# A change to a kernel

A Trainium2 kernel in raw Bass. Each change is traced through the code before it is run; then its result is given, and at the end why.

## The inputs

From the reference program:

~~~python
D_MODEL = 1024
BATCH = 1
SEQ = 256
DEPTH = 2
N_MEM = 256
ATT_GROUPS = ((128, 1), (512, 4), (2048, 16))
N_ATT_GROUPS = len(ATT_GROUPS)
ATT_HEADS = 4
ATT_HEAD_DIM = 128
ATT_WIDTH = ATT_HEADS * ATT_HEAD_DIM
Q_BLOCK = 128
HGRN_EXPAND = 128
HGRN_WIDTH = D_MODEL
HGRN_HEADS = HGRN_WIDTH // HGRN_EXPAND
HGRN_CHUNK = 64
D_FF = 2816
X_HEADS = 4
X_HEAD_DIM = D_MODEL // X_HEADS
ROPE_THETA = 10000.0
EPS = 1e-6
IN_SIZES = (N_ATT_GROUPS * ATT_WIDTH,) * 3 + (HGRN_WIDTH,) * 4 + (D_MODEL,) * 2
N_IN = sum(IN_SIZES)
HEAD_DIM = 64
D_MIX = D_MODEL
N_HEADS_A = 4
N_HEADS_B = 4
N_HEADS_C = D_MIX // HEAD_DIM - N_HEADS_A - N_HEADS_B
ROPE_DIM = HEAD_DIM // 4
ROPE_THETA_2 = 500000.0
MOBA_BLOCK = 256
MOBA_TOPK = 3
DSA_TOPK = 256
IDX_HEADS = 8
IDX_DIM = 64
N_MOD = 9
RMS_EPS = 1e-6
NEG = -1e30
D_IN = sum(SPLIT_SIZES)
_drawn_inputs = setup_inputs
def setup_inputs(seed=0):
    out = dict(first_inputs(seed))
    for name, value in second_inputs(seed + 1).items():
        if name != "x":
            out[name + "_2"] = value
    return out
def setup_inputs(seed=0):
    import zlib
    import numpy as np
    out = dict(_drawn_inputs(seed))
    spreads = {}
    factors = {'ffn1_norm': 3.086,
     'hgrn_head_norm': 4.608,
     'xattn_norm': 8.0,
     'mem_norm': 7.478,
     'ffn2_norm': 3.87,
     'qk_g_2': 8.0,
     'out_g_2': 4.01}
    for name, (base, spread) in spreads.items():
        noise = np.random.default_rng([zlib.crc32(name.encode()), seed]).standard_normal(out[name].shape)
        drawn = base * np.exp(spread * noise) if base else spread * noise
        out[name] = __import__('jax').numpy.asarray(drawn.astype(out[name].dtype))
    for name, factor in factors.items():
        out[name] = (out[name] * factor).astype(out[name].dtype)
    return out
~~~

## The kernel

This version passes the check below. Parts that the changes do not touch are left out, as marked.

~~~python
from contextlib import ExitStack
import numpy as np
import concourse.bass as bass
from concourse import mybir
F32 = mybir.dt.float32
F32R = mybir.dt.float32r
BF16 = mybir.dt.bfloat16
I32 = mybir.dt.int32
U8 = mybir.dt.uint8
ACT = mybir.ActivationFunctionType
ALU = mybir.AluOpType
AX = mybir.AxisListType
P = 128
T = 256
# ... lines 15 to 17 left out
D_FF = 2816
CHUNKS = D_FF // T
EPS = 1e-6
GROUPS = ((128, 1), (512, 4), (2048, 16))
NG = len(GROUPS)
HEADS = 4
DH = 128
HG = 8
XHD = 256
NEG = -1e30
PICKED = -3e38
RING = 4
HIGHS = 3
TILE = 2048
FFN_TILES = 3 * CHUNKS
TWO_PI = 2 * np.pi
FFN_A = 0
MIX = FFN_A + FFN_TILES
M_F, M_Q, M_I = MIX, MIX + 4, MIX + 8
M_QK, M_V = MIX + 12, MIX + 24
M_OG, M_GA, M_GB = MIX + 30, MIX + 34, MIX + 38
M_YB, M_YA = MIX + 42, MIX + 46
# ... lines 40 to 47 stand in the diff
HA, HB, HC = 4, 4, 8
IDX = 8
ROPE_DIM = 16
TOPK = min(256, T // 4)
ADA_TILES = 9 * D // T
PER_FFN = CHUNKS
ADA_SLOTS = 4 * DEPTH * PER_FFN
MODS = 9 * KD
FFN_C = 0
Z_QI = FFN_C + FFN_TILES
Z_KI = Z_QI + 2
Z_B = Z_KI + 1
Z_A = Z_B + 2
Z_V = Z_A + 2
Z_C = Z_V + 4
Z_O = Z_C + 4
FFN_D = Z_O + 4
TILES_2 = FFN_D + FFN_TILES
USES_1 = [(TILES_1 - j + RING - 1) // RING for j in range(RING)]
USES_2 = [(TILES_2 - j + RING - 1) // RING for j in range(RING)]
V1_FFN1, V1_MIX, V1_HEAD, V1_X, V1_MEM, V1_FFN2 = (KD * i for i in range(6))
# ... lines 69 to 96 left out
def program(nc, x_t, mem_t, pos, stream, ada, vec, con, lmask, out):
    with ExitStack() as ctx:
# ... lines 99 to 110 left out
        qk = sb("qk", [P, 24, T])
        val = sb("val", [P, 2, NG * HEADS * DH])
        hq_at = (nc.sbuf_base + 31) // 32 * 32
        hq = sb("hq", [P, KD, T])
        hk = sb("hk", [P, KD, T])
# ... lines 116 to 121 left out
        e_buf = [sb("e0", [P, KD, T]), sb("e1", [P, KD, T])]
# ... lines 123 to 131 left out
        mem_hi = at("mem_hi", [P, KD, T], qk_at + KD * T * 4, F32R)
        mem_lo = at("mem_lo", [P, KD, T], qk_at + 2 * KD * T * 4, F32R)
        o_hi = at("o_hi", [P, KD, T], hq_at, F32R)
        o_lo = at("o_lo", [P, KD, T], hi_at, F32R)
        att_hi = at("att_hi", [P, HEADS, T], hb_at, F32R)
        att_lo = at("att_lo", [P, HEADS, T], hb_at + HEADS * T * 4, F32R)
# ... lines 138 to 159 left out
        ada_odd = val[:].rearrange("p a v -> p (a v)")[:, PER_FFN * T:(PER_FFN + 1) * T]
        ada_acc = val[:].rearrange("p a v -> p (a v)")[:, 0:PER_FFN * T].rearrange("p (u n) -> p u n", n=T)
# ... lines 162 to 169 left out
        for name in (
            "dve_chain", "act_chain", "pool_chain", "w_hi_ready", "w_lo_ready", "merged_hi", "mem_hi_ready", "att_hi_ready", "o_hi_ready", "silu_done", "hidden_step", "prod_done", "x_ready", "sq_ready",
            "ss_ready", "var_ready", "rstd_ready", "h_ready", "evac_done", "forget_exp", "forget_ready", "log_ready",
# ... lines 173 to 175 left out
            "att_ready", "yb_used", "ya_used", "merged", "mem_ready", "store", "load", "vec_ready",
# ... lines 177 to 183 left out
        S = type("S", (), s)
# ... lines 185 to 189 left out
                before = l * (16 * USES_2[j]) + 16 * (DEPTH * USES_1[j] + p // RING + 1)
            eng.wait_ge(loaded[j], before)
        def high(act, l, block, p):
            if p >= (TILES_1, TILES_2)[block - 1]:
                return
            if p >= HIGHS:
                act.wait_ge(S.tile_done, p - HIGHS + 1)
            slot_wait(act, l, block, p)
            nc.scalar.activation(w_hi[:, p % HIGHS, :], ring[:, p % RING, :], ACT.Copy).then_inc(S.w_hi_ready, 1)
        def low(dve, block, p):
            if p >= (TILES_1, TILES_2)[block - 1]:
                return
            dve.wait_ge(S.w_hi_ready, p + 1)
            nc.vector.tensor_tensor(ring_lo[:, p % RING, :], ring[:, p % RING, :],
                                    w_hi[:, p % HIGHS, :].bitcast(F32), ALU.subtract).then_inc(S.w_lo_ready, 1)
        def triple(out, w, x, start, stop, group=False):
            for n, (a, b) in enumerate(((w[0], x[0]), (w[0], x[1]), (w[1], x[0]))):
                mm = nc.tensor.matmul(out, a, b, start=start and n == 0, stop=stop and n == 2,
                                      skip_group_check=group)
            return mm
        def weights(p, a, b):
# ... lines 211 to 222 stand in the diff
        def project_tok(pe, p, bank, src):
            pe.wait_ge(S.w_lo_ready, p + 1)
            for t in range(2):
                for k in range(KD):
                    mm = triple(ps[:, bank, t * T:(t + 1) * T], both(src, k, t * P, (t + 1) * P),
                                weights(p, k * T, (k + 1) * T), k == 0, k == KD - 1)
            mm.then_inc(S.tile_done, 1)
        def stream_in(sp, l, tiles, base, last_layer):
            full = tiles // RING
            with sp.Fori(1, full) as g:
                for j in range(RING):
                    sp.wait_ge(S.tile_done, g * RING + (j - RING + 1))
                    sp.dma_start(ring[:, j, :], tile_at(g * RING + l * tiles + (base + j))).then_inc(loaded[j], 16)
            for p in range(full * RING, tiles):
                sp.wait_ge(S.tile_done, p - RING + 1)
                sp.dma_start(ring[:, p % RING, :], tile_at(l * tiles + (base + p))).then_inc(loaded[p % RING], 16)
            def ahead(l):
                for j in range(RING):
                    last = (tiles - 1 - j) // RING * RING + j
                    sp.wait_ge(S.tile_done, last + 1)
                    sp.dma_start(ring[:, j, :], tile_at(l * tiles + (base + tiles + j))).then_inc(loaded[j], 16)
# ... lines 244 to 251 left out
        h2 = (h_hi, h_lo)
        def square(act, x_count, b, src=x):
            if x_count:
                act.wait_ge(S.x_ready, x_count - 3 + b)
            nc.scalar.activation(e_buf[0][:, 2 * b:2 * b + 2, :], src[:, 2 * b:2 * b + 2, :],
# ... lines 257 to 273 left out
        def norm_pe(pe, n, sq):
            for k in range(KD):
                if k % 2 == 0:
                    pe.wait_ge(S.sq_ready, 4 * n + k // 2 + 1)
                mm = nc.tensor.matmul(ps[:, 0, 0:T], ones, sq[:, k, :], start=(k == 0), stop=(k == KD - 1))
            mm.then_inc(S.ss_ready, 1)
# ... lines 280 to 294 left out
        def norm_dve(dve, chain, n, shift=None):
            def scaled(q):
                part = e_buf[1][:, 2 * q:2 * q + 2, :]
                nc.vector.tensor_tensor(part, part, rstd[:].unsqueeze(1).broadcast_to([P, 2, T]),
                                        ALU.mult).then_inc(S.h_scaled, 1)
            def remainder(q):
                dve.wait_ge(S.h_hi_ready, 4 * n + q + 1)
                if shift is None:
                    ins = nc.vector.tensor_tensor(h_lo[:, 2 * q:2 * q + 2, :], e_buf[1][:, 2 * q:2 * q + 2, :],
                                                  h_hi[:, 2 * q:2 * q + 2, :].bitcast(F32), ALU.subtract)
                else:
                    for k in (2 * q, 2 * q + 1):
                        ins = nc.vector.scalar_tensor_tensor(out=h_lo[:, k, :], in0=e_buf[1][:, k, :],
                                                             scalar=shift[:, k:k + 1],
                                                             in1=h_hi[:, k, :].bitcast(F32),
                                                             op0=ALU.add, op1=ALU.subtract)
                ins.then_inc(S.h_ready, 1)
            rstd_dve(dve, chain, n)
            scaled(0)
            scaled(1)
            remainder(0)
            scaled(2)
            remainder(1)
            scaled(3)
            remainder(2)
            remainder(3)
        def ffn_pe(pe, p0, f, n):
            def gate_up(i, t, inputs=None):
                for which, done in ((0, S.silu_done), (1, S.prod_done)):
# ... lines 324 to 327 left out
                    for a in range(2):
                        for k in range(KD):
                            if inputs is not None and which == 0 and a == 0 and k % 2 == 0:
                                pe.wait_ge(S.h_ready, inputs + k // 2 + 1)
                            mm = triple(ps[:, 2 * which + i % 2, a * T:(a + 1) * T],
                                        weights(p0 + t + which, k * T + a * P, k * T + (a + 1) * P),
                                        both(h2, k), k == 0, k == KD - 1)
# ... lines 335 to 348 left out
            gate_up(0, 0, inputs=4 * n)
# ... lines 350 to 426 left out
        def residual(dve, ready, bank, scale, then=None):
            for b in range(4):
                ready(b)
                if isinstance(scale, float):
                    part = x[:, 2 * b:2 * b + 2, :].rearrange("p k t -> p (k t)")
                    nc.vector.scalar_tensor_tensor(out=part, in0=ps[:, bank + b, :], scalar=scale, in1=part,
                                                   op0=ALU.mult, op1=ALU.add).then_inc(S.x_ready, 1)
                else:
                    for k in (2 * b, 2 * b + 1):
                        ins = nc.vector.scalar_tensor_tensor(
                            out=x[:, k, :], in0=ps[:, bank + b, (k % 2) * T:(k % 2 + 1) * T],
# ... lines 438 to 441 left out
        with nc.Block() as block:
# ... lines 443 to 455 left out
            def _(pool):
# ... lines 457 to 459 left out
                nc.gpsimd.memset(val[:], 0.0).then_inc(S.vec_ready, 1)
            @block.tensor
            def _(pe):
                pe.wait_ge(S.con_loaded, 16)
                norm_pe(pe, 0, e_buf[0])
# ... lines 465 to 529 left out
        def one_pe(pe, l):
            norm_pe(pe, 0, e_buf[0])
            ada_pe(pe)
            ffn_pe(pe, FFN_A, 0, 0)
            norm_pe(pe, 1, e_buf[0])
            pe.wait_ge(S.ada_done, PER_FFN)
            ada_pe(pe)
            project(pe, MIX, 0, h2, inputs=4)
            for n in range(1, 12):
                if n >= 3:
                    pe.wait_ge(S.evac_done, n - 2)
                (project_tok if n >= 8 else project)(pe, MIX + n, n % 3, h2)
            def rotate(n):
                pe.wait_ge(S.evac_done, 12 + n + 1)
# ... lines 544 to 547 left out
                nc.tensor.matmul(ps[:, 3, :], C(C_R1, P), qk[:, 2 * n:2 * n + 2, :].rearrange("p k t -> p (k t)"),
                                 start=True, stop=True).then_inc(S.rot_done, 1)
            def level(i):
                if i < LEVELS:
                    pe.wait_ge(S.e_ready, i + 1)
                sta, mov = (e_buf[i % 2], e_buf[i % 2]) if i < LEVELS else (hk, hq)
# ... lines 554 to 568 left out
            for i in range(LEVELS + 1):
                for n in (2 * i, 2 * i + 1):
                    pe.wait_ge(S.evac_done, 12 + n - 2)
                    (project if n < 12 else project_tok)(pe, M_QK + n, (12 + n) % 3, h2)
# ... lines 573 to 577 left out
            def gate_tile(n):
                pe.wait_ge(S.evac_done, 30 + n - 1 if n >= 2 else 30)
                project(pe, M_OG + n, n % 2, h2)
# ... lines 581 to 602 left out
            def scores(hd):
# ... lines 604 to 609 left out
                for g in range(NG):
                    q, k = qk[:, g * HEADS + hd, :], qk[:, (NG + g) * HEADS + hd, :]
# ... lines 612 to 624 left out
            def weigh(hd):
                pe.wait_ge(S.pt_ready, hd + 1)
                if hd >= 1:
                    pe.wait_ge(S.att_ready, hd)
                o = ps[:, 7, (hd % 2) * T:(hd % 2 + 1) * T]
                for g in range(NG):
                    v = slice((g * HEADS + hd) * DH, (g * HEADS + hd + 1) * DH)
                    nc.tensor.matmul(o, val[:, 0, v], prob_t[:, g, 0:T], start=(g == 0), stop=False,
                                     skip_group_check=True)
                    mm = nc.tensor.matmul(o[:, P:T], val[:, 1, v], prob_t[:, g, T:T + P], start=False,
# ... lines 635 to 637 left out
            for hd in range(HEADS):
# ... lines 639 to 647 left out
            pe.wait_ge(S.scores_read, 2 * HEADS)
            weigh(HEADS - 1)
            pe.wait_ge(S.o_ready, 1)
            for b in (0, 1, 2):
                if b == 0:
                    pe.wait_ge(S.pt_ready, HEADS)
                project(pe, M_YB + b, 4 + b, (o_hi, o_lo))
            pe.wait_ge(S.att_ready, HEADS)
            project(pe, M_YB + 3, 7, (o_hi, o_lo))
            pe.wait_ge(S.evac_done, 42)
            for j in range(2):
                p = M_YA + j
                pe.wait_ge(S.w_lo_ready, p + 1)
                for n in range(4):
                    for k in range(HEADS):
                        mm = triple(ps[:, 2 * j + n // 2, (n % 2) * T:(n % 2 + 1) * T],
                                    weights(p, k * 512 + n * P, k * 512 + (n + 1) * P),
                                    both((att_hi, att_lo), k), k == 0, k == HEADS - 1)
                mm.then_inc(S.tile_done, 1)
            pe.wait_ge(S.mem_ready, 1)
            for n in range(2):
                pe.wait_ge(S.yb_used, n + 1)
                project(pe, M_KV0 + n, 4 + n, (mem_hi, mem_lo))
# ... lines 671 to 692 stand in the diff
                        mm = nc.tensor.matmul(ps[:, 4 + hd % 2, t * T:(t + 1) * T],
                                              qk[:, 8 + 2 * hd + k, t * P:(t + 1) * P], qk[:, 2 * hd + k, :],
                                              start=(k == 0), stop=(k == 1))
                mm.then_inc(S.scores_done, 1)
            def x_flip(hd):
                pe.wait_ge(S.probs_ready, HEADS + hd + 1)
                if hd >= 2:
                    pe.wait_ge(S.pt_ready, HEADS + hd - 1)
                for kt in range(2):
                    for t in range(2):
# ... lines 703 to 709 stand in the diff
                    for kt in range(2):
                        c = hd * XHD + dt * P
                        mm = nc.tensor.matmul(ps[:, hd, dt * T:(dt + 1) * T], val[:, kt, c:c + P],
# ... lines 713 to 727 stand in the diff
        def one_act(act, l):
            chain = Chain(act, S.act_chain)
            act.sem_inc(S.silu_done, 2)
            for b in range(4):
                square(act, 0, b)
            high(act, l, 1, FFN_A)
            rstd_act(act, 0)
            split_act(act, 0)
            for j in range(1, HIGHS):
                high(act, l, 1, FFN_A + j)
            ffn_act(act, l, 1, FFN_A, 0)
            act.wait_ge(S.ada_done, PER_FFN - 1)
            for b in range(4):
                square(act, 4, b)
            rstd_act(act, 1)
            split_act(act, 1)
            high(act, l, 1, MIX - 1 + HIGHS)
            def evac(p, out, bank, func=ACT.Copy, scale=1.0):
                act.wait_ge(S.tile_done, p + 1)
                src = ps[:, bank, :]
                if len(out.shape) == 3:
                    src = src.rearrange("p (a t) -> p a t", a=2)
                nc.scalar.activation(out, src, func, scale=scale).then_inc(S.evac_done, 1)
                high(act, l, 1, p + HIGHS)
            for n in range(4):
                evac(M_F + n, hk[:, 2 * n:2 * n + 2, :], n % 3, ACT.Exp, -1.0)
            for n in range(4):
                evac(M_Q + n, hq[:, 2 * n:2 * n + 2, :], (4 + n) % 3, ACT.Copy, P ** -0.5)
            evac(M_I, hi[:, :, 0:T], 8 % 3)
# ... lines 757 to 759 left out
            for n in range(1, 4):
                evac(M_I + n, hi[:, :, n * T:(n + 1) * T], (8 + n) % 3)
# ... lines 762 to 764 left out
            for i in range(LEVELS + 1):
                if i < LEVELS:
                    decay(i)
                for n in (2 * i, 2 * i + 1):
                    dst = qk[:, 2 * n:2 * n + 2, :] if n < 12 else val[:, :, (n - 12) * T:(n - 11) * T]
                    evac(M_QK + n, dst, (12 + n) % 3)
            def gate(n):
                if n < 4:
                    if n == 0:
                        act.wait_ge(S.e_ready, LEVELS)
                    evac(M_OG + n, hb[:, 2 * n:2 * n + 2, :], n % 2, ACT.Silu)
                else:
# ... lines 777 to 779 left out
                    evac(M_OG + n, buf[:, 2 * (n % 4):2 * (n % 4) + 2, :], n % 2, ACT.Tanh, 0.5)
            gate(0)
            gate(1)
            for g in range(2):
# ... lines 784 to 786 left out
                nc.scalar.activation(hk[:, 4 * g:4 * g + 4, :], part, ACT.Copy)
# ... lines 788 to 812 left out
            for hd in range(HEADS):
# ... lines 814 to 816 left out
                if hd >= 1:
                    weighed(hd - 1)
                if hd < 3:
                    gate(n)
                    n += 1
                flipped(hd)
            weighed(HEADS - 1)
            act.wait_ge(S.vec_ready, 1)
            for k in range(KD):
                ins = nc.scalar.activation(mem_hi[:, k, :], mem[:, k, :], ACT.Copy,
                                           scale=v_now[:, V1_MEM + k:V1_MEM + k + 1])
            ins.then_inc(S.mem_hi_ready, 1)
            for b in range(4):
                act.wait_ge(S.tile_done, M_YB + b + 1)
                high(act, l, 1, M_YB + b + HIGHS)
            for j in range(2):
                act.wait_ge(S.tile_done, M_YA + j + 1)
                high(act, l, 1, M_YA + j + HIGHS)
            for j in range(2):
                act.wait_ge(S.ya_used, 2 + j + 1)
# ... lines 837 to 845 stand in the diff
                act.wait_ge(S.tile_done, M_OUT + b + 1)
# ... lines 847 to 860 stand in the diff
                for t in range(2):
                    ins = nc.scalar.activation(p[:, t * T:(t + 1) * T], p[:, t * T:(t + 1) * T], ACT.Exp,
                                               bias=small[:, 4 * (hd % 2) + t:4 * (hd % 2) + t + 1],
                                               accum_out=small[:, 4 * (hd % 2) + 2 + t:4 * (hd % 2) + 3 + t])
                ins.then_inc(S.exp_ready, 1)
            def x_flipped(hd):
                act.wait_ge(S.pt_done, HEADS + hd + 1)
                if hd >= 2:
                    act.wait_ge(S.pv_done, HEADS + hd - 1)
                pt = prob_t[:].rearrange("p a b -> p (a b)")
                nc.scalar.activation(pt[:, (hd % 2) * 512:(hd % 2 + 1) * 512], ps[:, 6 + hd % 2, :],
                                     ACT.Copy).then_inc(S.pt_ready, 1)
            def x_weighed(hd):
                act.wait_ge(S.pv_done, HEADS + hd + 1)
# ... lines 875 to 886 stand in the diff
                    high(act, l, 1, X_O + b + HIGHS)
                square(act, 12, b)
            rstd_act(act, 3)
            split_act(act, 3)
            high(act, l, 1, FFN_B - 1 + HIGHS)
            ffn_act(act, l, 1, FFN_B, 1)
        def one_dve(dve, l):
            chain = Chain(dve, S.dve_chain)
            dve.sem_inc(S.prod_done, 2)
            chain(nc.vector.tensor_copy(v_now[:, 0:V1_W], vec_sb[:, bass.ds(l * V1_W + VEC_1, V1_W)]))
            chain(nc.vector.tensor_copy(lb_now[:, 1, :], lb[:].rearrange("p l k -> p (l k)")[:, bass.ds(l * KD, KD)]))
            nc.vector.tensor_scalar(lb_now[:, 0, :], lb_now[:, 1, :], -1.0, 1.0, ALU.mult, ALU.add)
            nc.vector.memset(small[:, 15:16], 0.0).then_inc(S.vec_ready, 1)
            for b in range(4):
                ins = gains(dve, 0, v_now[:, V1_FFN1:V1_FFN1 + KD], b)
            chain(ins)
            low(dve, 1, FFN_A)
            norm_dve(dve, chain, 0)
            for j in range(1, HIGHS):
                low(dve, 1, FFN_A + j)
# ... lines 907 to 910 left out
            norm_dve(dve, chain, 1)
# ... lines 912 to 915 left out
            dve.wait_ge(S.evac_done, 4)
            chain(nc.vector.tensor_scalar(hk[:], hk[:], 1.0, None, ALU.add))
            for hd in range(HG):
                ins = nc.vector.reciprocal(hk[:, hd, :], hk[:, hd, :])
# ... lines 920 to 925 left out
            for hd in range(HG):
                ins = nc.vector.tensor_scalar(hk[:, hd, :], hk[:, hd, :], lb_now[:, 0, hd:hd + 1],
                                              lb_now[:, 1, hd:hd + 1], ALU.mult, ALU.add)
            chain(ins)
            nc.vector.tensor_scalar(hb[:], hk[:], 2.0 ** -64, None, ALU.max).then_inc(S.forget_ready, 1)
            low(dve, 1, M_Q + 3 + HIGHS)
            chain(nc.vector.tensor_scalar(hk[:], hk[:], -1.0, 1.0, ALU.mult, ALU.add))
# ... lines 933 to 939 left out
            def args(i):
# ... lines 941 to 943 left out
                elif i == 0:
                    dve.wait_ge(S.h_ready, 8)
# ... lines 946 to 963 left out
            def factors(i):
                if i == 0:
                    dve.wait_ge(S.evac_done, 8)
# ... lines 967 to 969 left out
                nc.vector.tensor_tensor(lo, lo, halves(hk, half)[0], ALU.mult)
                nc.vector.tensor_tensor(hi_, hi_, halves(hq, half)[1], ALU.mult).then_inc(S.e_ready, 1)
            def gather(i):
                if i == 0:
                    dve.wait_ge(S.a_zeroed, 1)
                for g in range(2):
# ... lines 976 to 979 left out
                    else:
                        src = ps[:, 4 + 2 * g:6 + 2 * g, :].rearrange("p b (a two t) -> p (b a) two t", a=2, two=2)
                        for t in range(2):
                            ins = nc.vector.copy_predicated(
                                a_hg[:, 4 * g:4 * g + 4, 2 * t, :],
                                lm[:, i - 1, :].unsqueeze(1).broadcast_to([P, 4, P]), src[:, :, t, :])
# ... lines 986 to 1012 left out
            hk_flat = hk[:].rearrange("p k t -> p (k t)")
# ... lines 1014 to 1017 left out
            def o_gated():
                dve.wait_ge(S.evac_done, 34)
                for hd in range(HG):
                    ins = nc.vector.scalar_tensor_tensor(out=hk[:, hd, :], in0=hk[:, hd, :],
# ... lines 1022 to 1028 left out
            def o_split():
                chain(nc.vector.tensor_copy(o_hi[:], hk[:]))
                nc.vector.tensor_tensor(o_lo[:], hk[:], o_hi[:].bitcast(F32), ALU.subtract).then_inc(S.o_ready, 1)
            def att_low(hd):
                dve.wait_ge(S.att_hi_ready, hd + 1)
                nc.vector.tensor_tensor(att_lo[:, hd, :], ps[:, 7, (hd % 2) * T:(hd % 2 + 1) * T],
                                        att_hi[:, hd, :].bitcast(F32), ALU.subtract).then_inc(S.att_ready, 1)
            def soften(hd, parts, count, mask, scale, at):
                p = prob[hd % 2]
                dve.wait_ge(S.scores_done, count + 1)
                for src, lo, hi_ in parts:
                    if mask is None:
                        ins = nc.vector.tensor_scalar(p[:, lo:hi_], src, scale, None, ALU.mult)
                    else:
                        ins = nc.vector.scalar_tensor_tensor(out=p[:, lo:hi_], in0=src, scalar=scale,
# ... lines 1044 to 1046 left out
                if mask is None:
                    ins.then_inc(S.scores_read, 1)
                    dve.wait_ge(S.scores_read, 2 * HEADS + hd + 1)
# ... lines 1050 to 1065 left out
            for hd in range(HEADS):
# ... lines 1067 to 1079 left out
            att_low(HEADS - 1)
            dve.wait_ge(S.mem_hi_ready, 1)
            for k in range(KD):
                ins = nc.vector.scalar_tensor_tensor(out=mem_lo[:, k, :], in0=mem[:, k, :],
                                                     scalar=v_now[:, V1_MEM + k:V1_MEM + k + 1],
                                                     in1=mem_hi[:, k, :].bitcast(F32), op0=ALU.mult, op1=ALU.subtract)
            ins.then_inc(S.mem_ready, 1)
            dve.wait_ge(S.evac_done, 42)
            for b in range(4):
                dve.wait_ge(S.tile_done, M_YB + b + 1)
                part = e_buf[0][:, 2 * b:2 * b + 2, :].rearrange("p k t -> p (k t)")
                nc.vector.scalar_tensor_tensor(out=part, in0=part, scalar=1.0, in1=ps[:, 4 + b, :],
                                               op0=ALU.add, op1=ALU.mult).then_inc(S.yb_used, 1)
                low(dve, 1, M_YB + b + HIGHS)
            dve.wait_ge(S.yb_used, 4)
            for j in range(2):
                dve.wait_ge(S.tile_done, M_YA + j + 1)
                part = e_buf[1][:, 4 * j:4 * j + 4, :].rearrange("p k t -> p (k t)")
                nc.vector.scalar_tensor_tensor(out=part, in0=part, scalar=1.0,
                                               in1=ps[:, 2 * j:2 * j + 2, :].rearrange("p b t -> p (b t)"),
                                               op0=ALU.add, op1=ALU.mult).then_inc(S.ya_used, 1)
                dve.wait_ge(S.ya_used, 2 * j + 1)
                nc.vector.tensor_tensor(part, part, e_buf[0][:, 4 * j:4 * j + 4, :].rearrange("p k t -> p (k t)"),
                                        ALU.add).then_inc(S.ya_used, 1)
                low(dve, 1, M_YA + j + HIGHS)
            for j in range(2):
                dve.wait_ge(S.merged_hi, j + 1)
                nc.vector.tensor_tensor(h_lo[:, 4 * j:4 * j + 4, :], e_buf[1][:, 4 * j:4 * j + 4, :],
                                        h_hi[:, 4 * j:4 * j + 4, :].bitcast(F32), ALU.subtract).then_inc(S.merged, 1)
            for n in range(2):
                low(dve, 1, M_KV0 + n + HIGHS)
            residual(dve, one_by_one(dve, M_OUT), 0, 0.5, lambda b: low(dve, 1, M_OUT + b + HIGHS))
# ... lines 1112 to 1123 stand in the diff
                    dve.wait_ge(S.pt_done, HEADS + hd - 1)
                soften(hd, ((ps[:, 4 + hd % 2, :], 0, 2 * T),), HEADS + hd, None, XHD ** -0.5, 4 * (hd % 2))
            def x_low(hd):
                dve.wait_ge(S.att_hi_ready, HEADS + hd + 1)
# ... lines 1128 to 1143 stand in the diff
                    low(dve, 1, X_O + b + HIGHS)
            residual(dve, one_by_one(dve, X_O), 4, 1.0, x_last)
            norm_dve(dve, chain, 3)
            low(dve, 1, FFN_B - 1 + HIGHS)
            ffn_dve(dve, l, 0, 1, FFN_B, 1)
            residual(dve, ffn_banks(dve, FFN_B, 1), 4, 0.5)
        def one_pool(pool, l):
            def free_a(i):
                pool.wait_ge(S.h_ready, 4) if i == 0 else pool.wait_ge(S.ss_ready, 1)
            def free_b(i):
                pool.wait_ge(S.h_ready, 16) if i == 0 else pool.wait_ge(S.ss_ready, 4)
            ada_pool(pool, l, 0, 0, free_a)
            pool.wait_ge(S.h_ready, 8)
            nc.gpsimd.memset(a_hg[:], 0.0).then_inc(S.a_zeroed, 1)
            for n in range(12):
                part = qk[:, 2 * n:2 * n + 2, :]
                pool.wait_ge(S.evac_done, 12 + n + 1)
                if n >= 1:
                    pool.wait_ge(S.rope_done, n)
                nc.gpsimd.tensor_tensor(rope_a[:], part, cos1[:].unsqueeze(1).broadcast_to([P, 2, T]),
                                        ALU.mult).then_inc(S.pool_chain, 1)
# ... lines 1165 to 1186 left out
        with nc.Block() as block:
# ... lines 1188 to 1192 left out
            def _(pe):
                norm_pe(pe, 0, e_buf[0])
# ... lines 1195 to 1207 left out
        fq = qk
# ... lines 1209 to 1218 left out
        hk_pairs, h_hi_pairs, h_lo_pairs = (b[:].rearrange("p (b j) t -> p j b t", b=2) for b in (hk, h_hi, h_lo))
# ... lines 1220 to 1224 left out
        def two_pe(pe, l):
            norm_pe(pe, 0, e_buf[0])
            ada_pe(pe)
            ffn_pe(pe, FFN_C, 0, 0)
            norm_pe(pe, 1, e_buf[0])
            pe.wait_ge(S.ada_done, PER_FFN)
            ada_pe(pe)
            def tile(n):
                p = Z_QI + n
                if n >= 3:
                    pe.wait_ge(S.evac_done, n - 2)
                if n == 5:
                    pe.wait_ge(S.wi_ready, 2)
                if n == 2:
                    pe.wait_ge(S.w_lo_ready, p + 1)
                    for k in range(KD):
                        mm = triple(ps[:, 2, 0:T], weights(p, k * T, k * T + P), both(h2, k), k == 0, k == KD - 1)
                    mm.then_inc(S.tile_done, 1)
                elif 7 <= n < 11:
                    project_tok(pe, p, n % 3, h2)
                else:
                    project(pe, p, n % 3, h2, inputs=4 if n == 0 else None)
# ... lines 1247 to 1252 left out
            def rotate(j):
# ... lines 1254 to 1256 left out
                else:
                    pe.wait_ge(S.evac_done, j + 1)
# ... lines 1259 to 1271 left out
            pe.wait_ge(S.evac_done, 3)
# ... lines 1273 to 1302 left out
            def sticks(c):
                pe.wait_ge(S.evac_done, 15)
# ... lines 1305 to 1329 left out
            def weigh(n, w, v, at, ready, done):
                pe.wait_ge(ready, n + 1)
# ... lines 1332 to 1334 left out
                nc.tensor.matmul(ps[r, 7, at:at + T], val[:, 0, v:v + HD], w[:, 0:T], start=True, stop=False,
                                 skip_group_check=True)
                nc.tensor.matmul(ps[r, 7, at + P:at + T], val[:, 1, v:v + HD], w[:, T:3 * P], start=False, stop=True,
# ... lines 1338 to 1363 left out
            for b in range(4):
                project(pe, Z_O + b, b, h2)
            norm_pe(pe, 2, e_buf[0])
            ffn_pe(pe, FFN_D, 1, 2)
        def two_act(act, l):
# ... lines 1369 to 1384 left out
            def evac(n):
                p = Z_QI + n
                act.wait_ge(S.tile_done, p + 1)
                src = ps[:, n % 3, :].rearrange("p (a t) -> p a t", a=2)
                if n == 2:
                    nc.scalar.activation(fq[:, 4, :], ps[:, 2, 0:T], ACT.Copy).then_inc(S.evac_done, 1)
                elif n < 2:
                    nc.scalar.activation(fq[:, 2 * n:2 * n + 2, :], src, ACT.Copy).then_inc(S.evac_done, 1)
                elif n < 7:
                    at = 5 + 2 * (n - 3)
                    if n == 3:
                        act.wait_ge(S.h_ready, 8)
                    nc.scalar.activation(e_buf[1][:, 2 * (n - 3):2 * (n - 3) + 2, :], src,
                                         ACT.Square).then_inc(S.head_sq, 1)
                    nc.scalar.activation(fq[:, at:at + 2, :], src, ACT.Copy).then_inc(S.evac_done, 1)
                elif n < 11:
                    nc.scalar.activation(val[:, :, (n - 7) * T:(n - 6) * T], src, ACT.Copy).then_inc(S.evac_done, 1)
                else:
                    at = 13 + 2 * (n - 11)
                    nc.scalar.activation(fq[:, at:at + 2, :], src, ACT.Copy).then_inc(S.evac_done, 1)
                high(act, l, 2, p + HIGHS)
# ... lines 1406 to 1412 left out
            for n in range(4):
                evac(n)
# ... lines 1415 to 1420 left out
            for j in range(NORMED, N_ROPE):
                head_rstd(j)
                evac(j + 1)
# ... lines 1424 to 1429 left out
            for n in range(8, 15):
                evac(n)
# ... lines 1432 to 1453 left out
            def pair_out(j):
                act.wait_ge(S.pv_done, 2 * j + 2)
                act.wait_ge(S.o_done, 2 * j + 2)
                src = ps[:, 7, :].rearrange("p (a t) -> p a t", a=2)
                nc.scalar.activation(hk_pairs[:, j, :, :], src, ACT.Copy)
                nc.scalar.activation(e_buf[0][:, 2 * j:2 * j + 2, :], src, ACT.Square).then_inc(S.o_sq, 1)
# ... lines 1460 to 1484 left out
        def two_dve(dve, l):
# ... lines 1486 to 1504 left out
            norm_dve(dve, chain, 0, parts[0])
# ... lines 1506 to 1512 left out
            norm_dve(dve, chain, 1, parts[3])
# ... lines 1514 to 1518 left out
            def rope(j):
                at, n = ropes[j]
                r = HD if n == 1 else P
                if j >= NORMED:
# ... lines 1523 to 1528 left out
                    dve.wait_ge(S.evac_done, j + 1)
# ... lines 1530 to 1548 left out
            for u, (qt, heads) in enumerate(units):
                dve.wait_ge(S.relu_ready, u + 1)
                part = score[:, 0:P] if qt == 0 else score[:, P:3 * P]
                for i, j in enumerate(heads):
                    w = w_idx[:, qt * IDX + j:qt * IDX + j + 1]
                    src = relu[:, u % 4, unit_cols(qt, i)]
                    if j == 0:
                        ins = nc.vector.tensor_scalar(part, src, w, None, ALU.mult)
                    else:
                        ins = nc.vector.scalar_tensor_tensor(out=part, in0=src, scalar=w, in1=part,
# ... lines 1559 to 1623 left out
            def pair_scaled(j):
# ... lines 1625 to 1627 left out
                for b in range(2):
                    k = 4 * b + j
                    ins = nc.vector.scalar_tensor_tensor(out=hk[:, k, :], in0=hk[:, k, :],
# ... lines 1631 to 1654 left out
            norm_dve(dve, chain, 2, parts[6])
# ... lines 1656 to 1658 left out
        def two_pool(pool, l):
            def free_c(i):
                pool.wait_ge(S.h_ready, 4) if i == 0 else pool.wait_ge(S.ss_ready, 1)
            def free_d(i):
                pool.wait_ge(S.h_ready, 12) if i == 0 else pool.wait_ge(S.ss_ready, 3)
            ada_pool(pool, l, 2 * DEPTH * PER_FFN, 0, free_c)
            for j, (at, n) in enumerate(ropes):
# ... lines 1666 to 1669 left out
                else:
                    pool.wait_ge(S.evac_done, j + 1)
# ... lines 1672 to 1747 left out
    v = np.asarray(v)
    return np.moveaxis(v.reshape(*v.shape[:-1], -1, P), -1, 0)
def by_columns(w):
    n = w.shape[1] // T
    return w.reshape(KD, P, n, T).transpose(2, 1, 0, 3).reshape(n, P, TILE)
def by_ffn(gate, up, down):
    g, u = by_columns(gate), by_columns(up)
    d = down.reshape(CHUNKS, 2, P, D).transpose(0, 2, 1, 3).reshape(CHUNKS, P, TILE)
    tiles = [g[0], u[0]]
    for i in range(1, CHUNKS):
        tiles += [g[i], u[i], d[i - 1]]
    return tiles + [d[CHUNKS - 1]]
def layer_one(a, l):
    w = a["w_in"][l]
    aw = NG * HEADS * DH
    q, k, v = w[:, :aw], w[:, aw:2 * aw], w[:, 2 * aw:3 * aw]
    qb, fb, ib, og, ga, gb = (w[:, 3 * aw + i * D:3 * aw + (i + 1) * D] for i in range(6))
    gu = a["ffn1_w_gu"][l]
    tiles = by_ffn(gu[:, :D_FF], gu[:, D_FF:], a["ffn1_w_down"][l])
    for part in (fb, qb, ib, q, k, v, og, ga, gb, a["w_hgrn_branch"][l]):
# ... lines 1768 to 1775 stand in the diff
    return tiles
def layer_two(a, l):
    w = a["w_in_2"][l]
    names = ("qa", "ka", "va", "qb", "kb", "vb", "qi", "ki", "wi", "qc", "kc", "vc")
    sizes = (HA * HD,) * 3 + (HB * HD,) * 3 + (IDX * HD, HD, IDX) + (HC * HD,) * 3
    part, at = {}, 0
    for name, size in zip(names, sizes):
        part[name] = w[:, at:at + size]
        at += size
    ki = np.zeros((D, T), w.dtype)
    ki[:, :HD], ki[:, HD:HD + IDX] = part["ki"], part["wi"]
    tiles = by_ffn(a["ffn_w1_2"][l, 0], a["ffn_w3_2"][l, 0], a["ffn_w2_2"][l, 0])
    for w_ in (part["qi"], ki, part["qb"], part["kb"], part["qa"], part["ka"], part["va"], part["vb"],
               part["vc"], part["qc"], part["kc"]):
        tiles += list(by_columns(w_))
    tiles += list(by_columns(a["w_out_2"][l]))
    tiles += by_ffn(a["ffn_w1_2"][l, 1], a["ffn_w3_2"][l, 1], a["ffn_w2_2"][l, 1])
    assert len(tiles) == TILES_2
    return tiles
def vectors(a):
# ... lines 1796 to 1810 left out
def kernel(**inputs):
    import concourse.bacc as bacc
    from concourse.bass_utils import run_bass_kernel_spmd as run
    a = {k: np.asarray(v) for k, v in inputs.items()}
    tiles = []
    for l in range(DEPTH):
        tiles += layer_one(a, l)
    for l in range(DEPTH):
        tiles += layer_two(a, l)
    con, lm = constants()
    mods = np.zeros((ADA_SLOTS, P, TILE), np.float32)
    for l in range(DEPTH):
        mods[l * ADA_TILES:(l + 1) * ADA_TILES] = by_columns(a["w_ada_2"][l])
    arrays = {
        "x_t": np.ascontiguousarray(a["x"][0].T), "mem_t": np.ascontiguousarray(a["mem"][0].T),
        "pos": np.ascontiguousarray(a["positions"]), "stream": np.stack(tiles), "ada": mods, "vec": vectors(a),
# ... lines 1827 to 1835 left out
~~~

## The check

Each version is built for the chip and then run in the instruction-level simulator with its race detector on. The run must end, and the outputs must be finite and agree with the reference within bounds. A version can fail by a data race, a semaphore race, a deadlock, NaN or inf, wrong values, a read of memory that it has not written, or a refusal by the build. The simulator fills memory that was never written with NaN and refuses most reads of bytes that still belong to an earlier tile.

## Change 1, to the kernel above

~~~diff
--- before.py
+++ after.py
@@ -40,8 +40,9 @@
 M_KV0 = M_YA + 2
 M_OUT = M_KV0 + 2
 M_KV1 = M_OUT + 4
-X_Q = M_KV1 + 6
-X_O = X_Q + 4
+X_Q = M_KV1 + 2
+X_V = X_Q + 4
+X_O = X_V + 4
 FFN_B = X_O + 4
 TILES_1 = FFN_B + FFN_TILES
 HD = 64
@@ -211,12 +212,12 @@
             return w_hi[:, p % HIGHS, a:b], ring_lo[:, p % RING, a:b]
         def both(pair, k, a=0, b=T):
             return pair[0][:, k, a:b], pair[1][:, k, a:b]
-        def project(pe, p, bank, src, inputs=None):
+        def project(pe, p, bank, src, inputs=None, ready=S.h_ready):
             pe.wait_ge(S.w_lo_ready, p + 1)
             for n in range(2):
                 for k in range(KD):
                     if inputs is not None and n == 0 and k % 2 == 0:
-                        pe.wait_ge(S.h_ready, inputs + k // 2 + 1)
+                        pe.wait_ge(ready, inputs + k // 2 + 1)
                     mm = triple(ps[:, bank, n * T:(n + 1) * T], weights(p, k * T + n * P, k * T + (n + 1) * P),
                                 both(src, k), k == 0, k == KD - 1)
             mm.then_inc(S.tile_done, 1)
@@ -671,22 +672,14 @@
             pe.wait_ge(S.merged, 2)
             for b in range(4):
                 project(pe, M_OUT + b, b, h2)
-            for n in range(2, 8):
-                if n < 4:
-                    pe.wait_ge(S.yb_used, n + 1)
-                else:
-                    pe.wait_ge(S.evac_done, 42 + n - 3)
-                if n == 4:
-                    norm_pe(pe, 2, e_buf[0])
-                (project if n < 4 else project_tok)(pe, M_KV1 + n - 2, 4 + n % 4, (mem_hi, mem_lo))
-            project(pe, X_Q, 0, h2, inputs=8)
-            for b in range(1, 4):
-                project(pe, X_Q + b, b, h2)
+            pe.wait_ge(S.yb_used, 3)
+            project(pe, M_KV1, 6, (mem_hi, mem_lo))
+            norm_pe(pe, 2, e_buf[0])
+            pe.wait_ge(S.yb_used, 4)
+            project(pe, M_KV1 + 1, 7, (mem_hi, mem_lo))
             def x_scores(hd):
-                pe.wait_ge(S.evac_done, 50 + hd + 1)
-                if hd < 2:
-                    pe.wait_ge(S.evac_done, 50)
-                else:
+                pe.wait_ge(S.evac_done, 46 + hd + 1)
+                if hd >= 2:
                     pe.wait_ge(S.scores_read, 2 * HEADS + hd - 1)
                 for t in range(2):
                     for k in range(2):
@@ -703,7 +696,11 @@
                         mm = nc.tensor.transpose(ps[:, 6 + hd % 2, kt * T + t * P:kt * T + (t + 1) * P],
                                                  prob[hd % 2][:, t * T + kt * P:t * T + (kt + 1) * P], ident)
                 mm.then_inc(S.pt_done, 1)
+            def x_value(hd):
+                pe.wait_ge(S.evac_done, 46 + hd + 1)
+                project_tok(pe, X_V + hd, hd, (mem_hi, mem_lo))
             def x_weigh(hd):
+                pe.wait_ge(S.evac_done, 50 + hd + 1)
                 pe.wait_ge(S.pt_ready, HEADS + hd + 1)
                 pt = prob_t[:].rearrange("p a b -> p (a b)")
                 for dt in range(2):
@@ -713,15 +710,28 @@
                                               pt[:, (hd % 2) * 512 + kt * T:(hd % 2) * 512 + (kt + 1) * T],
                                               start=(kt == 0), stop=(kt == 1))
                 mm.then_inc(S.pv_done, 1)
+            project(pe, X_Q, 0, h2, inputs=8)
+            project(pe, X_Q + 1, 1, h2)
             x_scores(0)
+            project(pe, X_Q + 2, 2, h2)
             x_scores(1)
-            for hd in range(HEADS):
-                x_flip(hd)
-                if hd + 2 < HEADS:
-                    x_scores(hd + 2)
-                x_weigh(hd)
-            pe.wait_ge(S.att_ready, 2 * HEADS)
-            for b in range(4):
+            x_flip(0)
+            project(pe, X_Q + 3, 3, h2)
+            x_scores(2)
+            x_flip(1)
+            x_value(0)
+            x_scores(3)
+            x_flip(2)
+            x_value(1)
+            x_weigh(0)
+            x_flip(3)
+            x_value(2)
+            x_weigh(1)
+            x_value(3)
+            x_weigh(2)
+            x_weigh(3)
+            project(pe, X_O, 4, h2, inputs=HEADS, ready=S.att_ready)
+            for b in range(1, 4):
                 project(pe, X_O + b, 4 + b, h2)
             norm_pe(pe, 3, e_buf[0])
             ffn_pe(pe, FFN_B, 1, 3)
@@ -837,9 +847,11 @@
                 nc.scalar.activation(h_hi[:, 4 * j:4 * j + 4, :], e_buf[1][:, 4 * j:4 * j + 4, :],
                                      ACT.Copy).then_inc(S.merged_hi, 1)
             def kv_evac(n):
-                p = M_KV0 + n if n < 2 else M_KV1 + n - 2
-                dst = qk[:, 2 * n:2 * n + 2, :] if n < 4 else val[:, :, (n - 4) * T:(n - 3) * T]
-                evac(p, dst, 4 + n % 4)
+                evac(M_KV0 + n if n < 2 else M_KV1 + n - 2, qk[:, 2 * n:2 * n + 2, :], 4 + n)
+            def q_evac(n):
+                evac(X_Q + n, qk[:, 8 + 2 * n:10 + 2 * n, :], n)
+            def v_evac(n):
+                evac(X_V + n, val[:, :, n * T:(n + 1) * T], n)
             kv_evac(0)
             kv_evac(1)
             for b in range(4):
@@ -847,14 +859,10 @@
                 high(act, l, 1, M_OUT + b + HIGHS)
             for b in range(4):
                 square(act, 8, b)
-            for n in range(2, 4):
-                kv_evac(n)
+            kv_evac(2)
             rstd_act(act, 2)
             split_act(act, 2)
-            for n in range(4, 8):
-                kv_evac(n)
-            for n in range(4):
-                evac(X_Q + n, qk[:, 8 + 2 * n:10 + 2 * n, :], n)
+            kv_evac(3)
             def x_exps(hd):
                 act.wait_ge(S.max_ready, HEADS + hd + 1)
                 p = prob[hd % 2]
@@ -875,12 +883,26 @@
                 nc.scalar.activation(h_hi[:, 2 * hd:2 * hd + 2, :],
                                      ps[:, hd, :].rearrange("p (a t) -> p a t", a=2),
                                      ACT.Copy).then_inc(S.att_hi_ready, 1)
+            q_evac(0)
+            q_evac(1)
             x_exps(0)
-            for hd in range(HEADS):
-                if hd + 1 < HEADS:
-                    x_exps(hd + 1)
-                x_flipped(hd)
-                x_weighed(hd)
+            q_evac(2)
+            x_flipped(0)
+            x_exps(1)
+            q_evac(3)
+            x_flipped(1)
+            x_exps(2)
+            v_evac(0)
+            x_exps(3)
+            v_evac(1)
+            x_weighed(0)
+            x_flipped(2)
+            v_evac(2)
+            x_weighed(1)
+            x_flipped(3)
+            v_evac(3)
+            x_weighed(2)
+            x_weighed(3)
             for b in range(4):
                 if b < 3:
                     act.wait_ge(S.tile_done, X_O + b + 1)
@@ -1112,12 +1134,8 @@
             for b in range(4):
                 gains(dve, 8, v_now[:, V1_X:V1_X + KD], b)
             low(dve, 1, M_KV1 + HIGHS)
+            norm_dve(dve, chain, 2)
             low(dve, 1, M_KV1 + 1 + HIGHS)
-            norm_dve(dve, chain, 2)
-            for n in range(2, 6):
-                low(dve, 1, M_KV1 + n + HIGHS)
-            for b in range(4):
-                low(dve, 1, X_Q + b + HIGHS)
             x_cuts = ((0, T), (T, 2 * T))
             def x_soften(hd):
                 if hd >= 2:
@@ -1128,16 +1146,18 @@
                 nc.vector.tensor_tensor(h_lo[:, 2 * hd:2 * hd + 2, :], ps[:, hd, :].rearrange("p (a t) -> p a t", a=2),
                                         h_hi[:, 2 * hd:2 * hd + 2, :].bitcast(F32),
                                         ALU.subtract).then_inc(S.att_ready, 1)
-            x_soften(0)
+            low(dve, 1, X_Q + HIGHS)
             for hd in range(HEADS):
-                if hd == 0:
-                    x_soften(1)
+                x_soften(hd)
+                low(dve, 1, X_Q + 1 + hd + HIGHS)
                 normalise(hd, HEADS + hd, 4 * (hd % 2), x_cuts)
-                if 1 <= hd < HEADS - 1:
-                    x_soften(hd + 1)
-                if hd >= 1:
-                    x_low(hd - 1)
-            x_low(HEADS - 1)
+            low(dve, 1, X_V + 1 + HIGHS)
+            x_low(0)
+            low(dve, 1, X_V + 2 + HIGHS)
+            x_low(1)
+            low(dve, 1, X_V + 3 + HIGHS)
+            x_low(2)
+            x_low(3)
             def x_last(b):
                 gains(dve, 12, v_now[:, V1_FFN2:V1_FFN2 + KD], b)
                 if b < 3:
@@ -1768,8 +1788,8 @@
         tiles += list(by_columns(part))
     tiles += list(a["w_att_branch"][l].reshape(HEADS, P, 2, 512).transpose(2, 1, 0, 3).reshape(2, P, TILE))
     kv = list(by_columns(a["xattn_wkv"][l]))
-    tiles += kv[:2] + list(by_columns(a["w_mix_out"][l])) + kv[2:]
-    tiles += list(by_columns(a["xattn_wq"][l])) + list(by_columns(a["xattn_wo"][l]))
+    tiles += kv[:2] + list(by_columns(a["w_mix_out"][l])) + kv[2:4]
+    tiles += list(by_columns(a["xattn_wq"][l])) + kv[4:] + list(by_columns(a["xattn_wo"][l]))
     gu = a["ffn2_w_gu"][l]
     tiles += by_ffn(gu[:, :D_FF], gu[:, D_FF:], a["ffn2_w_down"][l])
     assert len(tiles) == TILES_1
~~~

### Trace

1. The hunks, in order.
- Constants: `X_Q = M_KV1 + 2`, with a new `X_V`.
- `project` gains `ready`.
- PE: the two remaining K tiles use banks 6 and 7. The four V tiles move behind the Q tiles as `x_value` on banks 0 to 3. `x_scores` and `x_weigh` have new evac thresholds, and X_O starts on partial `att_ready`.
- ACT: `kv_evac`, `q_evac`, `v_evac` and a hand-written order of exps, flips and weighs.
- DVE: the places of `low` and `x_low` change.
- Host: the V tiles `kv[4:]` come after wq.

2. Indices. FFN_TILES is 33 and MIX is 33, so M_YB=75, M_YA=79, M_KV0=81, M_OUT=83, M_KV1=87. New X_Q=89, X_V=93, X_O=97 and FFN_B=101, the last as before. The host order is kv[:2] at 81, 82; w_mix_out at 83..86; kv[2:4] at 87, 88; wq at 89..92; kv[4:] at 93..96; wo at 97. It agrees with the kernel.

3. Do `high` and `low` run once per tile and in order? On ACT, kv_evac(0), kv_evac(1) give 84, 85; the M_OUT loop gives 86..89; kv_evac(2), kv_evac(3) give 90, 91; q_evac gives 92..95; v_evac gives 96..99; `X_O + b + HIGHS` for b<3 gives 100..102; then 103. DVE gives 84, 85, 86..89, 90, 91, then 92 from `X_Q + HIGHS`, 93..96 in the loop, 97, 98, 99 and 100 onward. Both are gapless. For `ring_lo`, `low(p)` follows `high(p)`, which waited for tile p-3, so tile p-4 in the same slot is finished.

4. Evac counts. The tiles before KV make 42. kv gives 43..46, q gives 47..50 and v gives 51..54. `x_scores(hd)` waits 47+hd, `x_value(hd)` 47+hd and `x_weigh(hd)` 51+hd. The last two match the reader of their bank: q_evac(hd) read bank hd before x_value writes it, and v_evac(hd) read it before x_weigh.

5. Banks 4 to 7. x_scores(0) writes bank 4, last read by kv_evac(0) at 43, and its wait is 47. x_flip(0) writes bank 6, read by kv_evac(2) at 45. X_O on bank 4 waits `att_ready` 5, which lies behind soften(2) in the DVE chain. Banks 6 and 7 are free because weigh(2) and weigh(3) waited for `pt_ready` 7 and 8. `norm_pe(2)` writes bank 0 after `sq_ready`, which follows the residual reads. No conflict appears.

6. Is there a cycle? First trip: tile 89 finishes, q_evac(0) runs, low(92) passes, scores(0) gives soften(0), then low(93) through q_evac(1), exps(0), normalise(0). PE runs 91, scores(1), flip(0). ACT runs q_evac(2), x_flipped(0), x_exps(1). Middle: PE runs 92 and scores(2); q_evac(3) supplies high(95), and DVE's low(95) comes after soften(2). Late: low(96) needs v_evac(0), which needs tile 93; that tile needs low(93), long past. low(97) needs tile 94, low(98) tile 95 and low(99) tile 96. Each is issued on PE ahead of anything that waits on those lows. The order drains; no deadlock.

7. The h buffers. x_weighed(0) writes `h_hi[:, 0:2]` after `pv_done` 5, and PE issued tile 92, the last h2 reader of X_Q, before weigh(0). MATMULs complete in program order, so this is ordered. `project(..., inputs=HEADS, ready=S.att_ready)` waits 5..8 for k pairs 0..3, the pair each x_low writes.

8. Which bytes do the moved V projections read? `x_value` uses `(mem_hi, mem_lo)`. The declaration is `mem_hi = at("mem_hi", [P, KD, T], qk_at + KD * T * 4, F32R)`. One qk row is T*4 = 1024 bytes and KD is 8, so mem_hi covers qk rows 8..15; mem_lo at `2 * KD * T * 4` covers rows 16..23. The line defining `qk_at` is left out; its name and this use put it at the start of qk.

9. Who writes rows 8..15 before that read? `evac(X_Q + n, qk[:, 8 + 2 * n:10 + 2 * n, :], n)`: q_evac(0) writes rows 8, 9 (mem_hi k=0,1), q_evac(1) rows 10, 11, q_evac(2) rows 12, 13, q_evac(3) rows 14, 15 (k=6,7). In the version before, all V tiles were projected before X_Q, so mem_hi was dead by then. Now x_value(0) runs after `x_scores(2)`, which waited `evac_done` 49: rows 8..13 already hold Q. V would be formed from Q plus mem_lo instead of the memory. No printed line restores or moves mem_hi.

10. Is the fourth overwrite at least ordered with x_value(0)? x_value(0) reads all k of mem_hi, rows 14, 15 included. q_evac(3) waits `tile_done` 93, that is tile 92. After tile 92 PE waits: scores(2), evac 49 and scores_read 9; flip(1), `probs_ready` 6; x_value(0), evac 47 and w_lo_ready 94. None is evac 50. Through the DVE: normalise(1) needs exps(1), which stands before q_evac(3) on ACT. Before it, DVE's low(94) needs high(94), issued by q_evac(2). low(93) came from q_evac(1). High(95), inside q_evac(3), is first needed by low(95) behind soften(2), later than normalise(1).

11. So q_evac(3)'s ACT write of qk rows 14, 15 and the PE read of mem_hi k=6,7 in tile 93 have no path between them in either direction. The first ordering wait is `x_scores(3)` at evac 50, issued after x_value(0). That is an unordered write and read of the same SBUF bytes.

12. Remaining: `val` columns by v_evac are read by x_weigh at 51+hd, ordered. prob_t halves: x_flipped(2) waits `pv_done` 5. prob: soften(2) waits `pt_done` 5. These hold.

13. Weighing. Two consequences share one cause, the mem_hi overlay on the Q rows. V is wrong on every schedule, and q_evac(3) against x_value(0) is unordered whatever the timing. The race detector meets the unordered pair while the program runs, before outputs are compared. The forecast is a data race, with wrong values the alternative if the detector misses the pair.

Verdict before the run: it fails with a data race (chance of passing: 3 in 100).

### Result

The version read memory that it had not written, or went out of bounds.

~~~text
RuntimeError: Attempt to read data for sbuf tensor mem_hi_54 (id: 27) accessed memory that's potentially conflicting with
  - qk (line 101, 
~~~

## Trying a fix

Steps 8 to 11 found it: `mem_hi` covers rows 8 to 15 of `qk`, where `q_evac` now writes Q before `x_value` reads. The message, cut after "line 101,", names that pair. Q needs another home; `e_buf[1]` is free between norm 2 and the gains after X_O.

~~~diff
--- before.py
+++ after.py
@@ -685,5 +685,5 @@
                     for k in range(2):
                         mm = nc.tensor.matmul(ps[:, 4 + hd % 2, t * T:(t + 1) * T],
-                                              qk[:, 8 + 2 * hd + k, t * P:(t + 1) * P], qk[:, 2 * hd + k, :],
+                                              e_buf[1][:, 2 * hd + k, t * P:(t + 1) * P], qk[:, 2 * hd + k, :],
                                               start=(k == 0), stop=(k == 1))
                 mm.then_inc(S.scores_done, 1)
@@ -850,5 +850,5 @@
                 evac(M_KV0 + n if n < 2 else M_KV1 + n - 2, qk[:, 2 * n:2 * n + 2, :], 4 + n)
             def q_evac(n):
-                evac(X_Q + n, qk[:, 8 + 2 * n:10 + 2 * n, :], n)
+                evac(X_Q + n, e_buf[1][:, 2 * n:2 * n + 2, :], n)
             def v_evac(n):
                 evac(X_V + n, val[:, :, n * T:(n + 1) * T], n)
~~~

`mem_hi` and `mem_lo` stay whole until tile 96. Tile 89 waits for `h_ready` 12, so norm 2 has finished with `e_buf[1]` before `q_evac(0)`; the gains that likely refill it follow X_O tiles, behind every `x_scores`. No space or count changes. The remaining risk is a left-out user of `e_buf[1]`, or a second fault in the new interleaving. The recounted waits drain, so a pass is likely. Chance of passing: 87 in 100.

The patched version passed the check.

The run confirms that Q in `e_buf[1]` removes the refusal, and that the new order of tiles ends with values within bounds; it was not run on a chip. The patch cures the fault, adds no wait and keeps the whole change. That the gains refill `e_buf[1]` was a guess at left-out lines, marked as likely. `hk`, which no printed line of layer one reads after `o_split`, might hold Q as well; that also rests on left-out lines.

## Why change 1 failed

The rule that decides the case comes from the stated check: most reads through one tensor of bytes that now belong to another are refused. The likely refused read is the k = 0 read of `x_value(0)`, since `x_scores(2)` has by then waited for evac 46 + 3 = 49; the printed message gives no instruction.

Before the change, every K and V projection preceded the Q evacuations, so `mem_hi` was dead by then.

A chip would be harmed too (not run): the waits force V to be formed partly from Q.

The trace in hindsight. Steps 8 and 9 reached the cause. Step 13 went wrong: "The race detector meets the unordered pair while the program runs, before outputs are compared." It compared the race only with the final comparison of outputs and left out the check that refuses a read of another tensor's bytes.

Step 9 already had what was needed: rows 8 to 13 are overwritten before `x_value(0)` on every schedule. The first k read touches row 8, while the unordered pair concerns only k = 6 and 7, later in the same loop. By order of events, and by certainty, the refused read comes first. Step 13's "wrong values" alternative missed it as well.

Step 10's missing order between `q_evac(3)` and `x_value(0)` holds on a recount: evac 50 is first awaited in `x_scores(3)`. No run shows it as a race. The patched version does not have it, since `q_evac` no longer writes `qk`.

To carry over. When a change moves a read later, or a write to shared bytes earlier, check whether the operand read is an overlay and which buffer's writes now fall between its last write and the moved read. If those writes are already ordered before the read, and their rows are read before the unordered ones, forecast the refused read ahead of a race on other rows of the same overlay.
